# A change to a kernel

A Trainium2 kernel in raw Bass. Each change is traced through the code before it is run; then its result is given, and at the end why.

## The inputs

From the reference program:

~~~python
D_MODEL = 1024
BATCH = 1
SEQ = 512
DEPTH = 2
DEC_BATCH = 8
DEC_SEQ = 8
PAST_LEN = 4096
PAGE_SIZE = 128
D_MIX = D_MODEL
D_HALF = D_MIX // 2
LRU_HEADS = 8
LRU_HEAD_DIM = D_HALF // LRU_HEADS
LRU_CONV = 4
RG_C = 8.0
SC_CONV = 3
FFN_CONV = 3
D_FF = 2816
N_IN = 5 * D_HALF
EPS = 1e-6
kernel_name = "hybrid_rglru_shortconv_convffn_step"
_drawn_inputs = setup_inputs
def setup_inputs(seed: int = 0) -> dict:
    key = jax.random.key(seed)
    ks = iter(jax.random.split(key, 40))
    nrm = lambda shape, s: jax.random.normal(next(ks), shape, jnp.float32) * s
    d = {}
    d["x_prompt"] = nrm((BATCH, SEQ, D_MODEL), 1.0)
    d["x_sample"] = nrm((DEC_BATCH, DEC_SEQ, D_MODEL), 1.0)
    d["c_prompt"] = nrm((BATCH, D_MODEL), 1.0)
    d["c_sample"] = nrm((DEC_BATCH, D_MODEL), 1.0)
    d["state_lru_h"] = nrm((DEPTH, DEC_BATCH, D_HALF), 0.5)
    d["state_lru_conv"] = nrm((DEPTH, DEC_BATCH, LRU_CONV - 1, D_HALF), 0.5)
    d["state_sc_conv"] = nrm((DEPTH, DEC_BATCH, SC_CONV - 1, D_HALF), 0.5)
    d["state_ffn_conv"] = nrm((DEPTH, DEC_BATCH, FFN_CONV - 1, D_FF), 0.5)
    d["w_ada"] = nrm((DEPTH, D_MODEL, 6 * D_MODEL), 0.5 * D_MODEL ** -0.5)
    d["b_ada"] = nrm((DEPTH, 6 * D_MODEL), 0.01)
    d["norm1_g"] = 1.0 + nrm((DEPTH, D_MODEL), 0.01)
    d["norm2_g"] = 1.0 + nrm((DEPTH, D_MODEL), 0.01)
    d["w_in"] = nrm((DEPTH, D_MODEL, N_IN), D_MODEL ** -0.5)
    d["lru_conv_w"] = nrm((DEPTH, LRU_CONV, D_HALF), LRU_CONV ** -0.5)
    d["lru_conv_b"] = nrm((DEPTH, D_HALF), 0.01)
    d["lru_wa"] = nrm((DEPTH, LRU_HEADS, LRU_HEAD_DIM, LRU_HEAD_DIM), LRU_HEAD_DIM ** -0.5)
    d["lru_ba"] = nrm((DEPTH, D_HALF), 0.01)
    d["lru_wx"] = nrm((DEPTH, LRU_HEADS, LRU_HEAD_DIM, LRU_HEAD_DIM), LRU_HEAD_DIM ** -0.5)
    d["lru_bx"] = nrm((DEPTH, D_HALF), 0.01)
    u = jax.random.uniform(next(ks), (DEPTH, D_HALF), jnp.float32, 0.9, 0.999)
    a0 = u ** (1.0 / RG_C)
    d["lru_lambda"] = jnp.log(a0) - jnp.log1p(-a0)
    d["sc_conv_w"] = nrm((DEPTH, SC_CONV, D_HALF), SC_CONV ** -0.5)
    d["w_out"] = nrm((DEPTH, D_MIX, D_MODEL), D_MIX ** -0.5)
    d["ffn_w_up"] = nrm((DEPTH, D_MODEL, 2 * D_FF), D_MODEL ** -0.5)
    d["ffn_conv_w"] = nrm((DEPTH, FFN_CONV, D_FF), FFN_CONV ** -0.5)
    d["ffn_w_down"] = nrm((DEPTH, D_FF, D_MODEL), D_FF ** -0.5)
    d["final_g"] = 1.0 + nrm((D_MODEL,), 0.01)
    return d
def setup_inputs(seed=0):
    import zlib
    import numpy as np
    out = dict(_drawn_inputs(seed))
    spreads = {}
    factors = {'norm1_g': 3.772,
     'norm2_g': 26.719,
     'lru_ba': 43.319,
     'lru_bx': 30.467,
     'final_g': 31.062,
     'lru_conv_b': 4.554}
    for name, (base, spread) in spreads.items():
        noise = np.random.default_rng([zlib.crc32(name.encode()), seed]).standard_normal(out[name].shape)
        drawn = base * np.exp(spread * noise) if base else spread * noise
        out[name] = __import__('jax').numpy.asarray(drawn.astype(out[name].dtype))
    for name, factor in factors.items():
        out[name] = (out[name] * factor).astype(out[name].dtype)
    return out
~~~

## The kernel

This version passes the check below. Parts that the changes do not touch are left out, as marked.

~~~python
import math
from contextlib import ExitStack
import concourse.bass as bass
from concourse import mybir
F32 = mybir.dt.float32
F32R = mybir.dt.float32r
ALU = mybir.AluOpType
ACT = mybir.ActivationFunctionType
P = 128
EPS = 1e-6
RG_C = 8.0
def hybrid_trunk_kernel(nc, a, o):
    L, D = a["w_ada"].shape[:2]
    SEQ = a["x_prompt"].shape[1]
    NB, TS = a["x_sample"].shape[:2]
# ... lines 16 to 18 left out
    KX, KH, KF = D // P, DH // P, DFF // P
    HALF = (SEQ + NB * TS) // 2
    HP, HB = SEQ // 2, NB // 2
    HS = HALF - HP
# ... lines 23 to 25 left out
    PADW = SB0 + NB * SW
    NJ = 1 + NB
# ... lines 28 to 31 left out
    V_FW, V_SH, V_SLC, V_SSC, V_SF, V_SP, V_NSP, VN = 108, 174, 206, 302, 366, 718, 722, 726
    VT = [(0, 108, 4, 0), (1, 98, 4, 108), (2, 96, 4, 206), (3, 64, 4, 302),
# ... lines 34 to 42 left out
    TL, PL = 96, 48
    MOD_SH1, MOD_G1, MOD_SH2, MOD_SC2, MOD_G2 = 0, 16, 24, 32, 40
    MOD_SC1 = 8
    with ExitStack() as ctx:
# ... lines 47 to 53 left out
        def sem(name):
            return ctx.enter_context(nc.semaphore(name))
# ... lines 56 to 68 left out
        VEC = sb("vec", [P, L, VN])
        CUR = sb("vec_now", [P, VN])
        MOD = sb("mod", [P, 6 * KX, NJ])
        GS = sb("gain", [P, KX, NJ])
# ... lines 73 to 75 left out
        IDN = sb("ident", [P, P])
# ... lines 77 to 83 left out
        XTMP = sb("x_tmp", [P, 2, NST_])
        SEL = sb("fold", [P, NJ])
        WORK = sb("work", [P, 15 * PADW])
        def wk(i):
            return WORK[:, i * PADW:(i + 1) * PADW]
        CIN = [wk(0), wk(1)]
        XC = [wk(2 + c) for c in range(KH)]
        Z = [wk(6 + c) for c in range(KH)]
        TR, TI, TT = wk(10), wk(11), wk(12)
        HID = [wk(13), wk(14)]
        UC, GE = [wk(2), wk(3)], [wk(4), wk(5)]
        ACC = wk(2)[:, 0:TOK]
        SQ = [wk(11)[:, 0:TOK], wk(12)[:, 0:TOK]]
        RS0 = wk(2)[:, 0:TOK]
        SS = SMALL[:, 128:134]
        NHF = NH[:].rearrange("p k h n -> p (k h n)")
        SQX = [NHF[:, j * D:(j + 1) * D] for j in range(4)] + [AW[:, 0:D], AW[:, D:2 * D]]
        T1 = [wk(3)[:, 0:TOK], wk(5)[:, 0:TOK]]
        T1_HEAD = [wk(0)[:, 0:TOK], wk(1)[:, 0:TOK]]
        DIAG0 = WORK[:, 13 * PADW:13 * PADW + 6 * P].rearrange("p (i n) -> p i n", i=6)
        RS = [wk(4)[:, 0:HALF], wk(10)[:, 0:HALF]]
        NSR = WORK[:, 7 * PADW:7 * PADW + 6 * P].rearrange("p (i n) -> p i n", i=6)
        FGB = WORK[:, 0:D]
        XROW = WORK[:, 0:6 * D].rearrange("p (a n) -> p a n", a=6)
        VROW = WORK[:, 6 * D:6 * D + 15 * P].rearrange("p (a n) -> p a n", a=15)
        X_ORDER = [0, 1, 4, 2, 3, 5]
        def vrow(l, i):
            return i if l else (13 if i == 0 else 6 + i)
        YROW = [RAW[:, i // 2].rearrange("p k n -> p (k n)")[:, (i % 2) * D:(i % 2 + 1) * D] for i in range(4)] \
            + [AW[:, 0:D], AW[:, D:2 * D]]
        PS = ctx.enter_context(nc.psum_tensor("ps", [P, 8, 512], F32))
        B_R, B_I, B_MISC, B_ADA = 4, 5, 6, 7
        B_GATE = [B_R, B_I]
        def block_of(q):
            return slice(q * HD, (q + 1) * HD)
        def halves(t):
            return t[:, 0:TOK].rearrange("p (h n) -> p h n", h=2)
        def pr(t3):
            return t3[:, :, 0:HP]
# ... lines 123 to 126 left out
        def spad(t):
            return t[:, SB0:PADW].rearrange("p (b n) -> p b n", b=NB)
        def sp4(t):
            return t[:, SB0:PADW].rearrange("p (h b n) -> p h b n", h=2, b=HB)[:, :, :, PADS:SW]
# ... lines 131 to 134 left out
        def token_tiles():
            return [(i, i // 2, (i % 2) * P, P) if i < 4 else (i, i - 4, HP, HS) for i in range(6)]
        def half_tiles(h):
            return [(t0, w, 3 * h + t0 // P) for _, hh, t0, w in token_tiles() if hh == h]
        def turned(i):
            return PS[:, 2 * (i % 3):2 * (i % 3) + 2, :].rearrange("p b (q n) -> p (b q) n", n=P)
        def scaled_rows(m):
            return T1_HEAD if m == 1 else T1
        def stat_bank(m, h):
            return PS[:, 2 if m == 2 * L + 1 and h else B_R + h, 400:406]
        def acc_of(h):
            return halves(ACC)[:, h]
        def k_pair(t, p, h):
            return t[:, 2 * p:2 * p + 2, h, :]
        def pair_and_half(m, j):
            return (j // 2, j % 2) if m == 1 else (j % 4, j // 4)
        Y_ORDER = [0, 1, 4, 2, 3, 5]
        Y_BANK = [6, 4, 6, 0, 4, 6]
        tile_done = sem("tile_done")
        half_done, norm_p = sem("half_done"), sem("norm_p")
        half_free = [sem("half_free0"), sem("half_free1")]
# ... lines 156 to 162 stand in the diff
        blk_full, gate_done, gate_read, xc_ready = sem("blk_full"), sem("gate_done"), sem("gate_read"), sem("xc_ready")
        lru_act, m2_ready, scan_ready = sem("lru_act"), sem("m2_ready"), sem("scan_ready")
        conv_out, gelu_out = sem("conv_out"), sem("gelu_out")
        lru_prod, prod_hi, mid_ready = sem("lru_prod"), sem("prod_hi"), sem("mid_ready")
        norm_f, norm_hi, norm_ready = sem("norm_f"), sem("norm_hi_ready"), sem("norm_ready")
        x_ready, sq_ready, acc_ready = sem("x_ready"), sem("sq_ready"), sem("acc_ready")
        stat_done, std_ready, diag_ready, rs_done = sem("stat_done"), sem("std_ready"), sem("diag_ready"), sem("rs_done")
        ns_ready, ns_rows, ns_out, ns_stored = sem("ns_ready"), sem("ns_rows"), sem("ns_out"), sem("ns_stored")
        dve_step, act_step, pool_step = sem("dve_step"), sem("act_step"), sem("pool_step")
        c_in, ident_ready = sem("c_in"), sem("ident_ready")
        x_in = [sem(f"x_in{i}") for i in range(6)]
        c_cols, c_sig, c_ready, v_cols, v_ready = sem("c_cols"), sem("c_sig"), sem("c_ready"), sem("v_cols"), sem("v_ready")
        x_cols, lam_e = sem("x_cols"), sem("lam_e")
        x_moved = sem("x_moved")
        fg_in, y_cols, y_rows, y_out = sem("fg_in"), sem("y_cols"), sem("y_rows"), sem("y_out")
        first_full = [sem(f"first_full{b}") for b in range(4)]
        first_used, first_rows, first_cols, first_mod = sem("first_used"), sem("first_rows"), sem("first_cols"), sem("first_mod")
        head_hi, head_lo, rs_copied, lam_ready = sem("head_hi"), sem("head_lo"), sem("rs_copied"), sem("lam_ready")
        v_first, v_in = sem("v_first"), [sem(f"v_in{l}") for l in range(L)]
        t1_ready, ns_read = sem("t1_ready"), sem("ns_read")
        NVEC, NFIRST = 16, 9
# ... lines 184 to 187 left out
            return l * TL + t + 5
        def read(l, t):
            return l * (TL // 2) + t // 2 + 2
        def vectors(engine, l, part, landed):
            def rows(name):
                return a[name][l].rearrange("(k p) -> k p", p=P)
            fs = a["state_ffn_conv"][l].rearrange("b k (c p) -> (b k c) p", p=P)
            for i, r, src in (
                    (0, V_BADA, rows("b_ada")), (0, V_N1, rows("norm1_g")), (0, V_N2, rows("norm2_g")),
                    (0, V_CW, a["lru_conv_w"][l].rearrange("k (c p) -> (k c) p", p=P)),
                    (0, V_CB, rows("lru_conv_b")), (0, V_BA, rows("lru_ba")), (0, V_BX, rows("lru_bx")),
                    (0, V_LAM, rows("lru_lambda")),
                    (0, V_SW, a["sc_conv_w"][l].rearrange("k (c p) -> (k c) p", p=P)),
                    (1, 0, a["ffn_conv_w"][l].rearrange("k (c p) -> (k c) p", p=P)),
                    (1, V_SH - V_FW, a["state_lru_h"][l].rearrange("b (c p) -> (b c) p", p=P)),
                    (2, 0, a["state_lru_conv"][l].rearrange("b k (c p) -> (b k c) p", p=P)),
# ... lines 204 to 219 stand in the diff
                sp.dma_start(RAW[:, s, 0:src.shape[1], :], src).then_inc(raw_full[s], 16)
            def first_block(b):
                if b >= 2:
                    sp.wait_ge(first_used, b - 1)
                ada0 = a["w_ada"][0].rearrange("(k p) c -> p k c", p=P)
                for j in range(2):
                    c0 = j * D + 256 * b
                    sp.dma_start(FIRST[b % 2][:, :, j, :], ada0[:, :, c0:c0 + 256]).then_inc(first_full[b], 16)
            def load_rows(part, s):
                src = a["w_in"][0, :, 256 * s:256 * s + 256].rearrange("(k p) c -> p k c", p=P)
                k = slice(0, KX // 2) if part == 0 else slice(KX // 2, KX)
                sp.dma_start(RAW[:, s, k, :], src[:, k, :]).then_inc(raw_full[s] if part else raw_rows[s], 16)
            first_block(0)
            load_rows(0, 0)
            load_rows(0, 1)
            first_block(1)
# ... lines 236 to 239 left out
            vectors(sp, 0, slice(NFIRST, None), v_in[0])
            for l in range(L):
# ... lines 242 to 251 left out
                for g, K in enumerate(GROUPS):
                    f0 = sum(GROUPS[:g])
                    with sp.Fori(0, K // 2) as q:
# ... lines 255 to 265 left out
            sp.wait_ge(lo_done, L * PL + 2)
            sp.dma_start(FGB, a["final_g"].rearrange("(u n) -> u n", u=1).broadcast_to([P, D])).then_inc(fg_in, 16)
            ys = o["y_sample"].rearrange("b t n -> (b t) n")
            for j, y in enumerate(Y_ORDER):
                i, h, t0, w = token_tiles()[y]
                sp.wait_ge(y_rows, j + 1)
                dst = o["y_prompt"][0, i * P:(i + 1) * P, :] if i < 4 else ys[h * HS:(h + 1) * HS, :]
                sp.dma_start(dst, YROW[i][0:w, :]).then_inc(y_out, 16)
            sp.wait_ge(y_out, 16 * 6)
        @block.gpsimd
        def _(pool):
            pool.sem_inc(ns_stored, 1)
            nc.gpsimd.memset(IDN[:], 0.0).then_inc(pool_step, 1)
            pool.wait_ge(pool_step, 1)
            nc.gpsimd.affine_select(out=IDN[:], in_=IDN[:], compare_op=ALU.not_equal, fill=1.0, base=0,
                                    pattern=[[-1, P]], channel_multiplier=1).then_inc(ident_ready, 1)
# ... lines 282 to 287 stand in the diff
                pool.wait_ge(ada_slices, n + 1)
                pool.dma_start(AW[:], a["w_ada"].rearrange("l (k p) c -> (l k) p c", p=P)
                               [bass.ds(chunk, 1), :, r * 2048:(r + 1) * 2048]
                               .rearrange("o p c -> p (o c)")).then_inc(ada_w_full, 16)
            pool.wait_ge(pool_step, 2)
            pool.wait_ge(first_full[3], 32)
            for l in range(1, L):
                vectors(pool, l, slice(None), v_in[l])
            for l in range(L):
                pool.wait_ge(gate_done, l * 8 + 1)
                for m, w in enumerate(("lru_wa", "lru_wx")):
                    for q in range(2):
                        src = a[w][l:l + 1].rearrange("o (c q) i j -> q i (o c) j", q=2)[q]
                        pool.dma_start(BLK[q * HD:(q + 1) * HD, m, :, q * HD:(q + 1) * HD], src).then_inc(blk_full, 16)
                for i, (lr, r) in enumerate(ada_rounds(l)):
                    with pool.Fori(0, KX) as k:
# ... lines 304 to 313 left out
        def _(pe):
            T = nc.tensor
# ... lines 316 to 320 left out
            def chunk(i, s, k, xh, xl, start, stop):
                r, c = i // 2, (i % 2) * P
                for h in range(2):
                    out = PS[:, 2 * s + h, 0:HALF]
                    T.matmul(out, WH[:, r, k, c:c + P], xh[:, k, h, :], start=start, stop=False)
                    T.matmul(out, WH[:, r, k, c:c + P], xl[:, k, h, :], start=False, stop=False)
                    last = T.matmul(out, WL[:, r, k, c:c + P], xh[:, k, h, :], start=False, stop=stop)
# ... lines 328 to 337 left out
            def half_chunk(i, s, k, h, xh, xl):
                r, c, out = i // 2, (i % 2) * P, PS[:, 2 * s + h, 0:HALF]
                T.matmul(out, WH[:, r, k, c:c + P], xh[:, k, h, :], start=(k == 0), stop=False)
                T.matmul(out, WH[:, r, k, c:c + P], xl[:, k, h, :], start=False, stop=False)
                return T.matmul(out, WL[:, r, k, c:c + P], xh[:, k, h, :], start=False, stop=(k == KX - 1))
# ... lines 343 to 377 left out
            def ada_slice(n, k):
                pe.wait_ge(ada_w_full, (n - KX) * 16 + 16)
                for g in range(4):
                    last = T.matmul(PS[32 * g:32 * g + 32, B_ADA, :], CT[:, k, :], AW[:, g * 512:(g + 1) * 512],
                                    start=(k == 0), stop=(k == KX - 1))
                last.then_inc(ada_slices, 1)
            def first_product(b):
# ... lines 385 to 387 left out
                for r in range(2):
                    for g in range(4):
                        last = T.matmul(PS[32 * g:32 * g + 32, B_ADA, :], CT[:, 4 * r + g, :],
# ... lines 391 to 393 left out
            def first_turn(b):
# ... lines 395 to 397 left out
                for q in range(4):
                    last = T.matmul(PS[:, B_MISC, 16 * q:16 * q + NJ], ADS[:, q * P:(q + 1) * P], SEL[:], start=True, stop=True)
                last.then_inc(first_cols, 1)
            def ada_turn(m):
                pe.wait_ge(ada_rows_ready, m)
                for q in range(4):
                    last = T.transpose(PS[:, B_MISC, q * P:(q + 1) * P], ADS[:, q * P:(q + 1) * P], IDN[:])
                last.then_inc(ada_cols_done, 1)
            def norm_stats(m, h):
                pe.wait_ge(acc_ready, m * 2 + (h - 1))
                for t0, w, c in half_tiles(h):
                    last = T.matmul(stat_bank(m, h)[0:w, c:c + 1], acc_of(h)[:, t0:t0 + w], AVG[:, 0:1],
                                    start=True, stop=True)
                last.then_inc(stat_done, 1)
            def norm_mean(m, h):
                pe.wait_ge(acc_ready, m * 2 + (h - 1))
                T.matmul(PS[:, B_R + h, 0:HALF], AVG[:], acc_of(h), start=True, stop=True).then_inc(stat_done, 1)
            def norm_spread(m, h):
                pe.wait_ge(diag_ready, h + 1)
                for t0, w, c in half_tiles(h):
                    last = T.matmul(PS[:, B_R + h, t0:t0 + w], ONE[0:w, :], DIAG0[0:w, c, 0:w],
# ... lines 419 to 434 left out
            T.transpose(PS[:, B_MISC, 0:72], VROW[0:72, 14, :], IDN[0:72, 0:72]).then_inc(c_cols, 1)
            def x_tile(j):
                i, h, t0, w = token_tiles()[X_ORDER[j]]
                pe.wait_ge(x_in[i], 16)
                if j >= 3:
                    pe.wait_ge(x_moved, j - 2)
                for k in range(KX):
                    last = T.transpose(turned(j)[:, k, 0:w], XROW[0:w, i, k * P:(k + 1) * P], IDN[0:w, 0:w])
                last.then_inc(x_cols, 1)
            def keep_busy(n):
                for _ in range(n):
                    T.matmul(PS[:, B_ADA, 0:P], AVG[:], AVG[:], start=True, stop=True)
            def first_part(k, h, tiles):
                for i in tiles:
                    half_chunk(i, i, k, h, NH, NL)
            keep_busy(6)
# ... lines 451 to 459 stand in the diff
            norm_spread(1, 0)
            pe.wait_ge(rs_copied, 1)
            x_tile(5)
# ... lines 463 to 472 stand in the diff
                first_part(k, 0, (0, 1))
            pe.wait_ge(lo_half, 1)
            for k in range(2):
                first_part(k, 0, (2,))
            first_product(1)
            pe.wait_ge(norm_ready, 2)
            first_part(0, 1, (0, 1, 2))
            first_turn(1)
            first_part(1, 1, (0, 1, 2))
            first_product(2)
            first_three(2, 2)
            first_three(3)
            first_product(3)
            first_three(4, 3)
            first_three(5)
            first_three(6)
            pe.wait_ge(first_mod, 4)
            pe.wait_ge(v_in[0], 16 * (NVEC - NFIRST))
            for i, n, b, c in VT[1:]:
                last = T.transpose(PS[:, b + 2, c:c + n], VROW[0:n, vrow(0, i), :], IDN[0:n, 0:n])
            last.then_inc(v_cols, 1)
            first_three(7)
            pe.wait_ge(v_ready, 3)
# ... lines 496 to 499 left out
            def y_part(j, ks):
                i, h, t0, w = token_tiles()[Y_ORDER[j]]
                for k in ks:
                    last = T.transpose(PS[0:w, Y_BANK[j] + k // 4, (k % 4) * P:(k % 4 + 1) * P], X[:, k, h, t0:t0 + w], IDN[:])
# ... lines 504 to 506 left out
            for l in range(L):
# ... lines 508 to 520 left out
                for t in range(4, T_WOUT + 4):
# ... lines 522 to 532 left out
                    if l == 0 and t == 5:
                        pe.wait_ge(v_in[1], 16 * NVEC)
                        pe.wait_ge(psum_free[0], 3)
                        for i, n, b, c in VT:
                            last = T.transpose(PS[:, b, c:c + n], VROW[0:n, vrow(1, i), :], IDN[0:n, 0:n])
                        last.then_inc(v_cols, 1)
                    if t in (9, 11, 13, 15):
                        c = (t - 9) // 2
                        if l == 0 and t == 9:
                            pe.wait_ge(v_ready, 5)
# ... lines 543 to 549 left out
                        for m in range(2):
                            for q in range(2):
                                rows, out = block_of(q), block_of(q ^ m)
                                T.matmul(PS[out, B_GATE[q], :], BLK[rows, m, c, q * HD:(q + 1) * HD], XC[c][rows, PADS:SB0],
                                         start=True, stop=True)
                        for m in range(2):
                            T.matmul(PS[:, B_MISC, m * NST_:(m + 1) * NST_], BLK[:, m, c, :],
# ... lines 557 to 579 left out
                for g, K in enumerate(GROUPS):
# ... lines 581 to 585 left out
                    with pe.Fori(0, 2 if g < 2 else 1) as q:
                        for i in range(4):
                            tile(l * PL + q * 2 + T_DN[g] // 2, i, MH, ML, range(K),
                                 (mid_ready, l * 30 + made) if i == 0 else None)
                            if g == 2 and i == 1:
# ... lines 591 to 593 left out
                                for j, (c0, n) in enumerate(NST):
                                    last = T.transpose(PS[0:n, B_MISC if j < 4 else B_R, (j % 4) * P:(j % 4 + 1) * P],
                                                       NS[:, c0:c0 + n], IDN[:])
# ... lines 597 to 611 left out
                if (h, i, k) == (1, 2, KX - 1):
                    pe.wait_ge(y_rows, 1)
                    y_tile(2)
            half_tiles_of_last_four((L - 1) * PL + T_DN[2] // 2 + 2, L * 2 + 1, after_last)
            pe.wait_ge(psum_free[0], read(L - 1, T_DN[2] + KX - 2))
            pe.wait_ge(x_ready, L * 24 - 1)
            y_part(3, range(KX - 1))
            pe.wait_ge(y_rows, 2)
            y_part(4, range(KX - 1))
            norm_stats(L * 2 + 1, 1)
            for j in (3, 4):
                y_part(j, [KX - 1]).then_inc(y_cols, 1)
            pe.wait_ge(y_rows, 3)
            y_tile(5)
        @block.scalar
        def _(act):
# ... lines 628 to 634 stand in the diff
                act.wait_ge(tile_done, l * TL + q * 4 + (2 * n + 2))
                A(WH[:, s], RAW[:, s], ACT.Copy).then_inc(hi_done, 1)
            def split_halves(l, n, part):
                s = n % 2
                if part == 0:
                    act.wait_ge(raw_full[s], l * (8 * PL) + 16 * (n // 2 + 1))
                    act.wait_ge(tile_done, l * TL + (2 * n + 2))
                    A(WH[:, s, 0:KX // 2], RAW[:, s, 0:KX // 2], ACT.Copy).then_inc(hi_half, 1)
                else:
                    A(WH[:, s, KX // 2:KX], RAW[:, s, KX // 2:KX], ACT.Copy).then_inc(hi_done, 1)
            def first_row(b):
                act.wait_ge(first_used, b + 1)
                if b:
                    act.wait_ge(first_cols, b)
                A(ADS[:], PS[:, B_ADA, :], ACT.Copy).then_inc(first_rows, 1)
            def ada_rows(m):
                act.wait_ge(ada_slices, m * 8 + 1)
                act.wait_ge(ada_cols_done, m - 1)
                A(ADS[:], PS[:, B_ADA, :], ACT.Copy).then_inc(ada_rows_ready, 1)
            def std(m, h):
                act.wait_ge(stat_done, m * 2 + (h - 1))
                A(STD[:, 3 * h:3 * h + 2], stat_bank(m, h)[:, 3 * h:3 * h + 2], ACT.Sqrt, bias=EPST[:])
                A(STD[0:HS, 3 * h + 2:3 * h + 3], stat_bank(m, h)[0:HS, 3 * h + 2:3 * h + 3], ACT.Sqrt,
                  bias=EPST[0:HS, :]).then_inc(std_ready, 1)
            def root_mean(m, h):
                act.wait_ge(stat_done, m * 2 + (h - 1))
                A(RS[h], PS[:, B_R + h, 0:HALF], ACT.Sqrt, bias=EPST[:]).then_inc(std_ready, 1)
            def square(e, i):
                act.wait_ge(x_ready, e * 12 + (i + 1))
                if i < 4:
                    A(halves(SQ[i % 2]), X[:, i], ACT.Square).then_inc(sq_ready, 1)
                else:
                    h = (i - 4) // 4
                    A(halves(SQ[i % 2])[:, h], X[:, 4 + i % 4, h], ACT.Square).then_inc(sq_ready, 1)
# ... lines 669 to 675 stand in the diff
                    k = 2 * p + e
                    ins = A(f[:, e, 0:HP], t[:, e, 0:HP], ACT.Identity, scale=GS[:, k, 0:1], bias=MOD[:, sh + k, 0:1])
                ins.then_inc(norm_p, 1)
                act.wait_ge(norm_p, n + 1)
                act.wait_ge(norm_f, n + 1)
                A(k_pair(NH, p, h), f, ACT.Copy).then_inc(norm_hi, 1)
            def end_and_norm(l, e, split0, split1, sh, between):
                m = e + 2
                for i in range(4, 8):
                    square(e, i)
                root_mean(m, 0)
                square(e, 8)
                norm_round(m, sh, 0)
                split(*split0)
                square(e, 9)
                norm_round(m, sh, 1)
# ... lines 692 to 702 left out
            A(SMALL[:, 0:72], PS[:, B_MISC, 0:72], ACT.Sigmoid).then_inc(c_sig, 1)
            act.preload_act_table(ACT.Sqrt)
            act.wait_ge(dve_step, 2)
            def token_squares(j):
                i, h, t0, w = token_tiles()[X_ORDER[j]]
                act.wait_ge(x_in[i], 16)
                c = 3 * h + t0 // P
                ins = A(SQX[j][0:w], XROW[0:w, i, :], ACT.Square, accum_out=SS[0:w, c:c + 1])
                if t0 == HP:
                    ins.then_inc(sq_ready, 1)
                    act.wait_ge(sq_ready, h + 1)
                    A(STD[:, 3 * h:3 * h + 2], SS[:, 3 * h:3 * h + 2], ACT.Sqrt, bias=EPST[:], scale=1.0 / D)
                    A(STD[0:HS, c:c + 1], SS[0:HS, c:c + 1], ACT.Sqrt, bias=EPST[0:HS, :], scale=1.0 / D).then_inc(std_ready, 1)
            def spread_row(h):
                act.wait_ge(rs_done, h + 1)
                A(halves(RS0)[:, h], PS[:, B_R + h, 0:HALF], ACT.Copy).then_inc(rs_copied, 1)
            for j in range(5):
# ... lines 720 to 732 stand in the diff
            head_split(1, 0)
            norm_round(1, MOD_SH1, 1)
            for b in range(1, 4):
                first_row(b)
                if b == 2:
                    head_split(0, 1)
                    head_split(1, 1)
                for h in range(2):
                    norm_round(1, MOD_SH1, 2 * b + h)
            act.wait_ge(v_cols, 2)
            A(VEC[:, 0, 108:366], PS[:, B_MISC, 108:366], ACT.Copy).then_inc(v_ready, 1)
            A(VEC[:, 0, 366:718], PS[:, B_ADA, 0:352], ACT.Copy).then_inc(v_ready, 1)
            for l in range(L):
                split(l, 2)
                for c in range(KH):
# ... lines 748 to 750 left out
                    A(pp(CIN[c % 2]), pr(slot(c)), ACT.Copy)
                    A(sp4(CIN[c % 2]), sm(slot(c)), ACT.Copy).then_inc(psum_free[c % 2], 1)
                split(l, 3)
                act.wait_ge(ns_stored, l + 1)
                for c in range(KH):
                    act.wait_ge(tile_done, done(l, T_CS + c))
                    A(pp(Z[c]), pr(slot(c % 2)), ACT.Copy)
                    A(sp4(Z[c]), sm(slot(c % 2)), ACT.Copy).then_inc(psum_free[c % 2], 1)
                    if c == 1:
                        split(l, 4)
                if l == 0:
                    act.wait_ge(v_cols, 3)
                    A(VEC[:, 1, 0:366], PS[:, B_R, 0:366], ACT.Copy).then_inc(v_ready, 1)
                    A(VEC[:, 1, 366:718], PS[:, B_I, 0:352], ACT.Copy).then_inc(v_ready, 1)
                    act.wait_ge(v_ready, 5)
                    for j in range(L):
                        A(SMALL[:, 80 + 4 * j:84 + 4 * j], VEC[:, j, V_LAM:V_LAM + 4], ACT.Abs).then_inc(act_step, 1)
# ... lines 768 to 770 left out
                def gates(c):
# ... lines 772 to 776 left out
                    for m, (row, v) in enumerate(((TR, V_BA), (TI, V_BX))):
# ... lines 778 to 781 left out
                        A(spad(row)[:, :, PADS:SW], PS[:, B_MISC, m * NST_:(m + 1) * NST_].rearrange("p (b t) -> p b t", t=TS),
# ... lines 783 to 789 left out
                def sc_round(c):
                    act.wait_ge(psum_free[c % 2], read(l, T_BS + c))
                    A(MH[:, 4 + c], halves(HID[c % 2]), ACT.Copy).then_inc(prod_hi, 1)
# ... lines 793 to 812 left out
                for c in range(KH):
# ... lines 814 to 821 left out
                    A(MH[:, c], halves(HID[c % 2]), ACT.Copy).then_inc(prod_hi, 1)
# ... lines 823 to 837 left out
                def up_quad(g, q, made, v_slot):
                    if v_slot == 0:
                        split(l, T_UP[g] // 2 + 1, q)
                    for e in range(2):
                        act.wait_ge(tile_done, l * TL + q * 4 + (T_UP[g] + e + 5))
                        A(pp(CIN[e]), pr(slot(e)), ACT.Copy)
                        A(sp4(CIN[e]), sm(slot(e)), ACT.Copy).then_inc(psum_free[e], 1)
# ... lines 845 to 848 left out
                    for e in range(2):
                        act.wait_ge(psum_free[e], l * PL + q * 2 + (T_UP[g] // 2 + 3))
                        A(MH[:, bass.ds(q * 2 + e, 1)].rearrange("p o h n -> p (o h) n"), halves(HID[e]), ACT.Copy)\
                            .then_inc(prod_hi, 1)
                made = 0
                for g, K in enumerate(GROUPS):
# ... lines 855 to 865 left out
                    else:
# ... lines 867 to 872 left out
                        for i, (c0, n) in enumerate(NST):
                            A(NSR[0:n, i, :], PS[0:n, B_MISC if i < 4 else B_R, (i % 4) * P:(i % 4 + 1) * P],
                              ACT.Copy).then_inc(ns_read, 1)
# ... lines 876 to 885 left out
        def _(dve):
# ... lines 887 to 903 left out
            def split_half(m, l, n, part):
                s, k = n % 2, slice(0, KX // 2) if part == 0 else slice(KX // 2, KX)
# ... lines 906 to 908 left out
            def low(dst_lo, src, hi, signal):
                V.tensor_tensor(dst_lo, src, hi.bitcast(F32), ALU.subtract).then_inc(signal, 1)
            def product(row, g2, g4, src, signal):
                V.tensor_tensor(pr(halves(row)), g2, pr(src), ALU.mult)
                V.tensor_tensor(sm(halves(row)), g4, sm(src), ALU.mult).then_inc(signal, 1)
            def modulation(m, c0, bias):
                dve.wait_ge(ada_cols_done, m)
                out = MOD[:, c0:c0 + 16, :].rearrange("p (g q) j -> p g q j", g=4)
                src = PS[:, B_MISC, :].rearrange("p (q g j) -> p g q j", q=4, g=4)[:, :, :, 0:NJ]
                b = bias.rearrange("p (g q u) -> p g q u", g=4, u=1).broadcast_to([P, 4, 4, NJ])
                V.tensor_tensor(out, src, b, ALU.add).then_inc(mod_ready, 1)
            def gains(c0, v):
                step(V.tensor_scalar(GS[:], MOD[:, c0:c0 + KX, :], 1.0, None, ALU.add))
                g = CUR[:, v:v + KX].rearrange("p (k u) -> p k u", u=1).broadcast_to([P, KX, NJ])
                step(V.tensor_tensor(GS[:], GS[:], g, ALU.mult))
# ... lines 924 to 935 left out
            def rstd(m, h):
# ... lines 937 to 939 left out
                if m == 1:
                    V.tensor_tensor(DIAG0[:, c:c + 3], IDN[:].rearrange("p (u n) -> p u n", u=1).broadcast_to([P, 3, P]),
                                    RST[:, c:c + 3].rearrange("p (i u) -> p i u", u=1).broadcast_to([P, 3, P]),
                                    ALU.mult).then_inc(diag_ready, 1)
# ... lines 944 to 949 left out
            def scaled(m, j, rs):
                n, (p, h) = m * 8 - 8 + j, pair_and_half(m, j)
                factor = rs[h].rearrange("p (u n) -> p u n", u=1).broadcast_to([P, 2, HALF])
                V.tensor_tensor(halves(scaled_rows(m)[j % 2]), k_pair(X, p, h), factor, ALU.mult).then_inc(t1_ready, 1)
                dve.wait_ge(t1_ready, n + 1)
            def sample_part(m, sh, j):
                p, h = pair_and_half(m, j)
                f, t = sm(halves(HID[j % 2])), sm(halves(scaled_rows(m)[j % 2]))
                step(V.tensor_tensor(f, t, seqs(GS, p, h), ALU.mult))
                V.tensor_tensor(f, f, seqs(MOD[:, sh:sh + KX], p, h), ALU.add).then_inc(norm_f, 1)
            def norm_low(m, j):
                p, h = pair_and_half(m, j)
                dve.wait_ge(norm_hi, m * 8 - 8 + j + 1)
                low(k_pair(NL, p, h), halves(HID[j % 2]), k_pair(NH, p, h), norm_ready)
            def normalise(m, sh, h, fill):
                scaled(m, 4 * h, RS)
                for p in range(5):
                    if p < 4:
                        sample_part(m, sh, 4 * h + p)
                    if p:
                        norm_low(m, 4 * h + p - 1)
# ... lines 971 to 973 left out
            def residual(wait, s, xm, mod, free, signal=None):
                dve.wait_ge(tile_done, wait)
                V.scalar_tensor_tensor(out=pr(xm), in0=pr(slot(s)), scalar=mod(0, 1), in1=pr(xm),
                                       op0=ALU.mult, op1=ALU.add)
                tmp = XTMP[:, s].rearrange("p (h b t) -> p h b t", h=2, t=TS)
                V.tensor_tensor(tmp, sm(slot(s)), perseq(mod(1, NJ)), ALU.mult).then_inc(psum_free[s], 1)
# ... lines 980 to 985 left out
            def half_residual(l, e, t, c, i):
# ... lines 987 to 992 left out
                V.scalar_tensor_tensor(out=x[:, 0:HP], in0=PS[:, 2 * s + h, 0:HP], scalar=MOD[:, c + mm, 0:1], in1=x[:, 0:HP],
                                       op0=ALU.mult, op1=ALU.add)
                tmp = XTMP[:, s].rearrange("p (h b t) -> p h b t", h=2, t=TS)[:, h]
                gate = MOD[:, c + mm, 1 + h * HB:1 + (h + 1) * HB].rearrange("p (b u) -> p b u", u=1).broadcast_to([P, HB, TS])
                ins = V.tensor_tensor(tmp, PS[:, 2 * s + h, HP:HALF].rearrange("p (b t) -> p b t", t=TS), gate, ALU.mult)
# ... lines 998 to 1003 left out
                xs = x[:, HP:HALF].rearrange("p (b t) -> p b t", t=TS)
                V.tensor_tensor(xs, xs, tmp, ALU.add).then_inc(x_ready, 1)
# ... lines 1006 to 1036 left out
            def conv3(out, row, w):
                step(V.tensor_scalar(out[:, PADS:], row[:, PADS:], w(2), None, ALU.mult))
                for k in range(2):
                    ins = V.scalar_tensor_tensor(out=out[:, PADS:], in0=row[:, k + 1:PADW - 2 + k], scalar=w(k),
                                                 in1=out[:, PADS:], op0=ALU.mult, op1=ALU.add)
                    if k == 0:
                        step(ins)
                return ins
            step(V.memset(CT[:], 0.0))
            step(V.memset(STD[:], 1.0))
            dve.wait_ge(c_sig, 1)
            step(V.tensor_tensor(CT[:, :, 0], PS[:, B_MISC, 0:8], SMALL[:, 0:8], ALU.mult))
            V.tensor_tensor(CT[:, :, 1:NJ], PS[:, B_MISC, 8:72].rearrange("p (b k) -> p k b", k=KX),
                            SMALL[:, 8:72].rearrange("p (b k) -> p k b", k=KX), ALU.mult).then_inc(c_ready, 1)
            V.tensor_tensor(SEL[:], IDN[:, 0:NJ], IDN[:, 32:32 + NJ], ALU.add).then_inc(dve_step, 1)
            step.n += 1
            dve.wait_ge(dve_step, step.n)
            for g in (2, 3):
                step(V.tensor_tensor(SEL[:], SEL[:], IDN[:, 32 * g:32 * g + NJ], ALU.add))
            def move_tile(j):
                i, h, t0, w = token_tiles()[X_ORDER[j]]
                dve.wait_ge(x_cols, j + 1)
# ... lines 1059 to 1065 stand in the diff
            rstd(1, 1)
            def head_low(s, part):
                k = slice(0, KX // 2) if part == 0 else slice(KX // 2, KX)
                dve.wait_ge(*((hi_done, s + 1) if part else ((hi_half, 1) if s else (head_hi, 1))))
                V.tensor_tensor(WL[:, s, k], RAW[:, s, k], WH[:, s, k].bitcast(F32), ALU.subtract)\
                    .then_inc(lo_done if part else (lo_half if s else head_lo), 1)
            def first_modulation(b):
                dve.wait_ge(first_cols, b + 1)
                out = MOD[:, 0:2 * KX, :].rearrange("p (s k) j -> p s k j", s=2)[:, :, 2 * b:2 * b + 2, :]
                src = PS[:, B_MISC, 0:64].rearrange("p (s e j) -> p s e j", s=2, e=2)[:, :, :, 0:NJ]
                bias = VEC[:, 0, 0:2 * KX].rearrange("p (s k u) -> p s k u", s=2, u=1)[:, :, 2 * b:2 * b + 2, :]\
                    .broadcast_to([P, 2, 2, NJ])
                V.tensor_tensor(out, src, bias, ALU.add).then_inc(first_mod, 1)
                dve.wait_ge(first_mod, b + 1)
# ... lines 1080 to 1086 stand in the diff
            scaled(1, 0, rs0)
            dve.wait_ge(v_ready, 1)
# ... lines 1089 to 1097 stand in the diff
            norm_low(1, 1)
            for b in range(1, 4):
                first_modulation(b)
                sample_part(1, MOD_SH1, 2 * b)
                if b == 2:
                    head_low(0, 1)
                scaled(1, 2 * b + 1, rs0)
                sample_part(1, MOD_SH1, 2 * b + 1)
                norm_low(1, 2 * b)
                if b == 2:
                    head_low(1, 1)
                if b < 3:
                    scaled(1, 2 * b + 2, rs0)
                norm_low(1, 2 * b + 1)
            dve.wait_ge(v_ready, 3)
            step(V.tensor_copy(CUR[:, 0:V_SP], VEC[:, 0, 0:V_SP]))
# ... lines 1114 to 1117 left out
            def softplus():
# ... lines 1119 to 1125 left out
                step(V.tensor_tensor(Zs, E, Q, ALU.mult))
                step(V.tensor_tensor(Z2, Zs, Zs, ALU.mult))
                step(V.tensor_scalar(Q, Z2, 1.0 / 17, None, ALU.mult))
                for d in (15, 13, 11, 9, 7, 5, 3):
                    step(V.scalar_tensor_tensor(out=Q, in0=Q, scalar=1.0 / d, in1=Z2, op0=ALU.add, op1=ALU.mult))
                step(V.scalar_tensor_tensor(out=Q, in0=Q, scalar=1.0, in1=Zs, op0=ALU.add, op1=ALU.mult))
                for l in range(L):
                    m0, q0 = M0[:, 4 * l:4 * l + 4], Q[:, 4 * l:4 * l + 4]
                    step(V.tensor_scalar(m0, VEC[:, l, V_LAM:V_LAM + 4], -1.0, 0.0, ALU.mult, ALU.max))
                    step(V.scalar_tensor_tensor(out=m0, in0=q0, scalar=2.0, in1=m0, op0=ALU.mult, op1=ALU.add))
                    step(V.tensor_scalar(VEC[:, l, V_SP:V_SP + 4], m0, RG_C, None, ALU.mult))
                    step(V.tensor_scalar(VEC[:, l, V_NSP:V_NSP + 4], m0, -RG_C, None, ALU.mult))
                V.tensor_copy(CUR[:, V_SP:VN], VEC[:, 0, V_SP:VN]).then_inc(lam_ready, 1)
            for l in range(L):
# ... lines 1140 to 1143 left out
                for c in range(KH):
# ... lines 1145 to 1151 left out
                    step(V.tensor_scalar(out, row[:, PADS:], cw[3], CUR[:, V_CB + c:V_CB + c + 1], ALU.mult, ALU.add))
                    for k in range(3):
                        ins = V.scalar_tensor_tensor(out=out, in0=row[:, k:PADW - 3 + k], scalar=cw[k], in1=out,
                                                     op0=ALU.mult, op1=ALU.add)
# ... lines 1156 to 1168 left out
                def c_times_h(c):
# ... lines 1170 to 1172 left out
                    V.tensor_tensor(pp(Z[c]), pp(Z[c]), pr(slot(s)), ALU.mult)
                    V.tensor_tensor(sp4(Z[c]), sp4(Z[c]), sm(slot(s)), ALU.mult).then_inc(psum_free[s], 1)
# ... lines 1175 to 1178 left out
                def lru_m2(c):
                    dve.wait_ge(lru_act, l * 8 + (2 * c + 1))
                    step(V.tensor_tensor(CIN[1][:, PADS:], TR[:, PADS:], TR[:, PADS:], ALU.mult))
                    V.scalar_tensor_tensor(out=TT[:, PADS:], in0=CIN[1][:, PADS:], scalar=1.0, in1=TT[:, PADS:],
                                           op0=ALU.add, op1=ALU.mult).then_inc(m2_ready, 1)
                    step(V.tensor_tensor(TI[:, PADS:], TI[:, PADS:], XC[c][:, PADS:], ALU.mult))
                def lru_scan(c):
                    dve.wait_ge(lru_act, l * 8 + (2 * c + 2))
                    step(V.tensor_tensor(TI[:, PADS:], TI[:, PADS:], TT[:, PADS:], ALU.mult))
# ... lines 1188 to 1191 left out
                    V.tensor_tensor_scan(XC[c][:, PADS:], TR[:, PADS:], TI[:, PADS:], 0.0, ALU.mult, ALU.add)\
# ... lines 1193 to 1261 left out
                if l < L - 1:
                    step(V.tensor_copy(BNEXT[:], VEC[:, l + 1, 0:16]))
# ... lines 1264 to 1290 left out
                for g, K in enumerate(GROUPS):
# ... lines 1292 to 1318 left out
                    else:
# ... lines 1320 to 1322 left out
                        if l < L - 1:
                            step(V.tensor_copy(CUR[:], VEC[:, l + 1, :]))
# ... lines 1325 to 1336 left out
            def y_row(j):
                i, h, t0, w = token_tiles()[Y_ORDER[j]]
                dve.wait_ge(y_cols, j + 1)
                V.scalar_tensor_tensor(out=YROW[i][0:w].rearrange("p (b n) -> p b n", b=2),
                                       in0=PS[0:w, Y_BANK[j]:Y_BANK[j] + 2, :],
                                       scalar=RST[0:w, 3 * h + t0 // P:3 * h + t0 // P + 1],
                                       in1=FGB[0:w].rearrange("p (b n) -> p b n", b=2),
                                       op0=ALU.mult, op1=ALU.mult).then_inc(y_rows, 1)
# ... lines 1345 to 1363 left out
_INS = ["x_prompt", "x_sample", "c_prompt", "c_sample", "state_lru_h", "state_lru_conv", "state_sc_conv",
# ... lines 1365 to 1367 left out
def kernel(**inputs):
# ... lines 1369 to 1376 left out
    L, DB, _, DH = inputs["state_lru_conv"].shape
    DFF = inputs["state_ffn_conv"].shape[3]
    shapes = [inputs["x_prompt"].shape, inputs["x_sample"].shape]
# ... lines 1380 to 1386 left out
~~~

## The check

Each version is built for the chip and then run in the instruction-level simulator with its race detector on. The run must end, and the outputs must be finite and agree with the reference within bounds. A version can fail by a data race, a semaphore race, a deadlock, NaN or inf, wrong values, a read of memory that it has not written, or a refusal by the build. The simulator fills memory that was never written with NaN and refuses most reads of bytes that still belong to an earlier tile. The race detector takes semaphore waits and drains, with what follows from them, as order. Queue order serves between TensorE's matmuls and transposes, except in the row-tile case below; on another engine it does not order a compute instruction's write after an earlier compute instruction's read, whatever the distance. It also counts as data races, when nothing orders them, two engines on one PSUM bank and 32-partition quadrant, reads included; two matmuls from different row tiles of one tiling mode into one bank and quadrant; and two Pool instructions in which different Q7 cores both read or both write the same 16 partitions, the cores being counted from each operand's start partition. A wait on an engine's compute instruction covers its earlier compute instructions. Most reads of SBUF or PSUM bytes last written under another tensor's name are refused, padding included.

## Change 1, to the kernel above

~~~diff
--- before.py
+++ after.py
@@ -156,7 +156,7 @@
         hi_half, lo_half = sem("hi_half"), sem("lo_half")
         psum_free = [sem("psum_free0"), sem("psum_free1")]
         raw_full = [sem("raw_full0"), sem("raw_full1")]
-        raw_rows = [sem("raw_rows0"), sem("raw_rows1")]
+        raw_rows, gain_ready = [sem("raw_rows0"), sem("raw_rows1")], sem("gain_ready")
         hi_done, lo_done = sem("hi_done"), sem("lo_done")
         ada_w_full, ada_slices = sem("ada_w_full"), sem("ada_slices")
         ada_rows_ready, ada_cols_done, mod_ready = sem("ada_rows_ready"), sem("ada_cols_done"), sem("mod_ready")
@@ -204,16 +204,18 @@
                     (3, 0, a["state_sc_conv"][l].rearrange("b k (c p) -> (b k c) p", p=P)),
                     (4, 0, fs[0:128]), (5, 0, fs[128:256]), (6, 0, fs[256:352]))[part]:
                 engine.dma_start(VROW[r:r + src.shape[0], vrow(l, i), :], src).then_inc(landed, 16)
+        def x_load(engine, j):
+            i, h, t0, w = token_tiles()[X_ORDER[j]]
+            xs = a["x_sample"].rearrange("b t n -> (b t) n")
+            src = a["x_prompt"][0, i * P:(i + 1) * P, :] if i < 4 else xs[h * HS:(h + 1) * HS, :]
+            engine.dma_start(XROW[0:w, i, :], src).then_inc(x_in[i], 16)
         @block.sync
         def _(sp):
             for r, src in ((0, a["c_prompt"]), (8, a["c_sample"])):
                 src = src.rearrange("b (k p) -> (b k) p", p=P)
                 sp.dma_start(VROW[r:r + src.shape[0], 14, :], src).then_inc(c_in, 16)
-            xs = a["x_sample"].rearrange("b t n -> (b t) n")
-            for y in X_ORDER:
-                i, h, t0, w = token_tiles()[y]
-                src = a["x_prompt"][0, i * P:(i + 1) * P, :] if i < 4 else xs[h * HS:(h + 1) * HS, :]
-                sp.dma_start(XROW[0:w, i, :], src).then_inc(x_in[i], 16)
+            for j in range(0, 6):
+                x_load(sp, j)
             def load(p, s, src):
                 src = src.rearrange("o (k p) c -> p (o k) c", p=P)
                 sp.wait_ge(lo_done, p + 1)
@@ -282,6 +284,7 @@
             nc.gpsimd.memset(ONE[:], 1.0).then_inc(ident_ready, 1)
             nc.gpsimd.memset(AVG[:], 1.0 / D).then_inc(ident_ready, 1)
             nc.gpsimd.memset(EPST[:], EPS).then_inc(ident_ready, 1)
+            vectors(pool, 0, slice(0, NFIRST), v_first)
             nc.gpsimd.memset(BLK[:], 0.0).then_inc(pool_step, 1)
             def ada_load(n, l, r, k):
                 chunk = l * KX + k
@@ -451,9 +454,6 @@
             for j in range(3):
                 x_tile(j)
             pe.wait_ge(c_ready, 1)
-            pe.wait_ge(v_first, 16 * NFIRST)
-            n = VT[0][1]
-            T.transpose(PS[:, B_MISC, 0:n], VROW[0:n, vrow(0, 0), :], IDN[0:n, 0:n]).then_inc(v_cols, 1)
             for j in (3, 4):
                 x_tile(j)
             pe.wait_ge(x_moved, 3)
@@ -463,10 +463,13 @@
             keep_busy(4)
             pe.wait_ge(x_moved, 6)
             norm_spread(1, 1)
+            pe.wait_ge(v_first, 16 * NFIRST)
+            n = VT[0][1]
+            T.transpose(PS[:, B_MISC, 0:n], VROW[0:n, vrow(0, 0), :], IDN[0:n, 0:n]).then_inc(v_cols, 1)
             first_product(0)
             pe.wait_ge(v_ready, 1)
             first_turn(0)
-            keep_busy(16)
+            keep_busy(14)
             pe.wait_ge(norm_ready, 1)
             pe.wait_ge(head_lo, 1)
             for k in range(2):
@@ -628,7 +631,6 @@
             A = nc.scalar.activation
             act.sem_inc(ada_rows_ready, 1)
             act.preload_act_table(ACT.Sigmoid)
-            vectors(act, 0, slice(0, NFIRST), v_first)
             def split(l, n, q=0):
                 s = n % 2
                 act.wait_ge(raw_full[s], l * (8 * PL) + q * 16 + 16 * (n // 2 + 1))
@@ -669,7 +671,9 @@
             def norm_round(m, sh, j):
                 n, (p, h) = m * 8 - 8 + j, pair_and_half(m, j)
                 f, t = (halves(r[j % 2]) for r in (HID, scaled_rows(m)))
-                act.wait_ge(*((norm_f if m == 1 else t1_ready), n + 1))
+                if m == 1:
+                    act.wait_ge(gain_ready, p + 1)
+                act.wait_ge(t1_ready, n + 1)
                 if j >= 2:
                     act.wait_ge(norm_ready, n - 1)
                 for e in range(2):
@@ -720,13 +724,13 @@
                 token_squares(j)
             spread_row(0)
             token_squares(5)
-            act.wait_ge(v_cols, 1)
-            A(VEC[:, 0, 0:108], PS[:, B_MISC, 0:108], ACT.Copy).then_inc(v_ready, 1)
             def head_split(s, part):
                 k = slice(0, KX // 2) if part == 0 else slice(KX // 2, KX)
                 act.wait_ge((raw_full if part else raw_rows)[s], 16)
                 A(WH[:, s, k], RAW[:, s, k], ACT.Copy).then_inc(hi_done if part else (hi_half if s else head_hi), 1)
             spread_row(1)
+            act.wait_ge(v_cols, 1)
+            A(VEC[:, 0, 0:108], PS[:, B_MISC, 0:108], ACT.Copy).then_inc(v_ready, 1)
             first_row(0)
             head_split(0, 0)
             norm_round(1, MOD_SH1, 0)
@@ -1059,7 +1063,6 @@
                 V.tensor_copy(X[:, :, h, t0:t0 + w], turned(j)[:, :, 0:w]).then_inc(x_moved, 1)
             for j in range(3):
                 move_tile(j)
-            dve.wait_ge(v_cols, 1)
             rstd(1, 0)
             for j in range(3, 6):
                 move_tile(j)
@@ -1080,7 +1083,8 @@
                 gain = GS[:, 2 * b:2 * b + 2, :]
                 step(V.tensor_scalar(gain, MOD[:, MOD_SC1 + 2 * b:MOD_SC1 + 2 * b + 2, :], 1.0, None, ALU.add))
                 g = VEC[:, 0, V_N1 + 2 * b:V_N1 + 2 * b + 2].rearrange("p (k u) -> p k u", u=1).broadcast_to([P, 2, NJ])
-                step(V.tensor_tensor(gain, gain, g, ALU.mult))
+                V.tensor_tensor(gain, gain, g, ALU.mult).then_inc(gain_ready, 1)
+                dve.wait_ge(gain_ready, b + 1)
             rs0 = [halves(RS0)[:, h] for h in range(2)]
             dve.wait_ge(x_moved, 6)
             dve.wait_ge(rs_copied, 1)
@@ -1089,9 +1093,9 @@
             first_modulation(0)
             sample_part(1, MOD_SH1, 0)
             head_low(0, 0)
+            norm_low(1, 0)
             dve.wait_ge(rs_copied, 2)
             scaled(1, 1, rs0)
-            norm_low(1, 0)
             sample_part(1, MOD_SH1, 1)
             head_low(1, 0)
             scaled(1, 2, rs0)
~~~

### Trace

**Step 1. The hunks in order.**
- Semaphores: adds `gain_ready`.
- `x_load` helper; sync loads all six x tiles in `X_ORDER`, as before, into `XROW` with `x_in[i]`.
- Pool: `vectors(pool, 0, slice(0, NFIRST), v_first)` is added before the `BLK` memset. Nine DMAs write `VROW[.., vrow(0,0), :]`.
- PE: the `v_first` wait and the transpose of `VROW[0:n, vrow(0,0), :]` into `B_MISC` move from after `c_ready` to after `norm_spread(1, 1)`. `keep_busy(16)` becomes 14.
- Act: its `vectors` call is removed.
- Act `norm_round`: for m == 1 the first `norm_f` wait becomes `gain_ready >= p+1`, then `t1_ready >= n+1`.
- Act: the `v_cols` wait and the copy to `VEC[:, 0, 0:108]` move behind `spread_row(1)`.
- DVE: `dve.wait_ge(v_cols, 1)` before `rstd(1, 0)` is removed.
- DVE: the gain multiply increments `gain_ready`, and DVE waits on it.
- DVE: `norm_low(1, 0)` moves before the `rs_copied >= 2` wait and `scaled(1, 1, rs0)`.

**Step 2. x loads and semaphore totals.** `range(0, 6)` over `X_ORDER` gives the same six sources, destinations and `x_in[i]` counts. `v_first` still receives nine increments of 16, so the PE wait for `16 * NFIRST` = 144 is the full count. Pool issues DMAs legally, with no cast. These lines are sound by themselves.

**Step 3. Do the new waits form a cycle?** Act needs `v_cols >= 1` after `spread_row(1)`, which needs `rs_done >= 2`. PE gives that in `norm_spread(1, 1)` and then reaches the transpose, which depends on Pool's DMAs only. Act copies and raises `v_ready` to 1; PE goes on to `first_turn(0)`; DVE passes `v_ready >= 1`. `first_modulation(0)` needs `first_cols >= 1`, which follows from `first_row(0)` on act and `first_turn(0)`. Act's `norm_round(.., 0)` needs `gain_ready >= 1`, raised inside `first_modulation(0)`, and `t1_ready >= 1` from `scaled(1, 0, rs0)`, issued earlier. `norm_low(1, 0)` needs `norm_hi >= 1`; act reaches it after `head_split(0, 0)`, with `norm_f >= 1` from `sample_part(.., 0)`. `head_low(0, 0)` needs `head_hi`, which act issues before `norm_round`. No cycle appears among the printed lines.

**Step 4. `norm_round` without the early `norm_f` wait.** At j = 0, p = 0 and `gain_ready >= 1` covers GS and, through `first_mod`, MOD columns for k = 0, 1. At j = 3, p = 1 needs 2, raised in `first_modulation(1)`. At j = 7, p = 3 needs 4, raised by b = 3. The prompt part of `HID[j%2]` was last read by `norm_low(j-2)`; `norm_ready >= n-1` covers it (j = 2 needs 1). The sample part goes to different columns. The later `norm_f >= n+1` still stands before the full copy to `NH`. This closes.

**Step 5. T1 buffers after the DVE reorder.** `scaled(1, 2, rs0)` rewrites `T1_HEAD[0]`, which act read in round 0; `norm_low(1, 0)` waits for `norm_hi >= 1` before it, which follows that read. `scaled(1, 1, rs0)` writes the other buffer, after `rs_copied >= 2`. Closed.

**Step 6. What did the removed `dve.wait_ge(v_cols, 1)` protect?** It stood directly before `rstd(1, 0)`, whose printed part writes `DIAG0[:, c:c + 3]`. Addresses in WORK are needed. The conv uses `out[:, PADS:]` against `row[:, k:PADW - 3 + k]`, so PADS = 3. `sp4` takes `PADS:SW` as TS = 8 columns, so SW = 11. `XC[c][rows, PADS:SB0]` holds the 512 prompt tokens, so SB0 = 515. `PADW = SB0 + NB * SW` = 515 + 88 = 603.
- `DIAG0` starts at 13 · 603 = 7839 and is 768 long: 7839..8607.
- `VROW` starts at 6 · 1024 = 6144 and is 1920 long: 6144..8064.
- `vrow(0, 0)` is 13, so that row block is 6144 + 1664 = 7808..7936.
- Block 14 (the c vectors) is 7936..8064.

`DIAG0` for h = 0 (c = 0, three blocks) is 7839..8223 on all 128 partitions. It covers 97 of the 128 columns of VROW block 13, on the partitions 0 to 107 that the nine DMAs fill, and all of block 14.

**Step 7. Is block 14 safe?** PE's transpose raises `c_cols`; act's Sigmoid raises `c_sig`; DVE waits `c_sig >= 1` long before `rstd`. The line count here covers block 14.

**Step 8. Is block 13 safe?** Its writers are the Pool DMAs with `v_first`. The only printed wait on `v_first` is PE's, which now follows `norm_spread(1, 1)`. Before `rstd(1, 0)` DVE passes `c_sig` and `x_cols` for three tiles; the stats reach it through act's `std_ready`, which depends on `x_in` and the squares. None of these waits for the vector DMAs. Lines 937 to 939 inside `rstd` are left out; a wait on `v_cols >= 1` there could not work, because PE now needs `diag_ready` twice before it raises `v_cols`.

So DVE's write of 7839..7936 and the DMA writes of the same bytes are unordered. The Trainium skill's DMA page says the completion semaphore at its full count is what shows that a DMA's data has landed; nobody on the DVE side holds it. PE's `norm_spread(1, 0)` read of `DIAG0[0:w, 0, 0:w]` is likewise unordered with the DMAs.

**Step 9. What of the values?** PE's transpose follows `diag_ready`, so DVE's write is always before that read. If the DMA landed first, the transpose reads diagonal entries in place of b_ada, norm1_g and the rest in 97 of 128 columns. If the DMA landed late, it damages the diagonal for `norm_spread`. Either order gives wrong numbers, finite at least in the first case. The race stands whichever order occurs.

**Step 10. PSUM for the moved transpose.** It writes `B_MISC` (bank 6), columns 0:108. The earlier readers of that bank are the Sigmoid and DVE's CT products, covered by `c_ready`. `x_tile` uses banks 0 to 5. `first_turn(0)` waits `v_ready >= 1`. No conflict.

**Step 11. Weighing.** The unordered overlap of the `v_first` DMAs with `DIAG0`, and the destroyed vectors, come from the same removed wait. The race exists on every schedule and is met when the second of the two accesses is made, well before any output is compared. The forecast is a data race; wrong values would be the result if it were not reported.

Verdict before the run: it fails with a data race (chance of passing: 3 in 100).

### Result

The version failed with a data race.

~~~text
RaceCondition: Single-core race (core 0)
WRITE(work_78) without proper synchronization with prior op WRITE(work_78) that updates v_first to 16, but this WRITE only waited on v_first >= 0. The prior op is SDMA packets on SWDGE queue 0 (qPoolDynamic) engines 0,1,2,3,4,5,6,7,8,9,10,11,12,13,14,15 (#0 on engine 0).
Prior Instruction I-397 :  PL DMACopy out=[dt.float32@work_78_set+7808:[[9045, 48], [1, 128]]] in=[dt.float32@in_b_ada_set:[[128, 48], [1, 128]]] queue=qPoolDynamic mode=Copy oob_is_err=True cce_op=AluOpType.bypass single_packet=False ant_dge_precooked=False  update:S[v_first]+=16
Current Instruction I-8894 : DVE TensorTensor wait:S[dve_step]>=7 out=[dt.float32@work_78_set+7839:[[9045, 128], [1, 384]]] in=[dt.float32@ident_68_set:[[128, 128], [0, 3], [1, 128]], dt.float32@rstd_73_set:[[6, 128], [1, 3], [0, 128]]] op=AluOpType.mult  update:S[diag_ready]++1
~~~

## Trying a fix

Steps 6 and 8 found this fault: I-8894, the `DIAG0` write at 7839, meets I-397, the `b_ada` rows at 7808, with `v_first` >= 0. A repair must separate the bytes: a DVE wait on `v_cols` would deadlock, whereas columns 8064 upward are clear of `VROW`.

~~~diff
--- before.py
+++ after.py
@@ -101,5 +101,5 @@
         T1 = [wk(3)[:, 0:TOK], wk(5)[:, 0:TOK]]
         T1_HEAD = [wk(0)[:, 0:TOK], wk(1)[:, 0:TOK]]
-        DIAG0 = WORK[:, 13 * PADW:13 * PADW + 6 * P].rearrange("p (i n) -> p i n", i=6)
+        DIAG0 = WORK[:, 6 * D + 15 * P:6 * D + 21 * P].rearrange("p (i n) -> p i n", i=6)
         RS = [wk(4)[:, 0:HALF], wk(10)[:, 0:HALF]]
         NSR = WORK[:, 7 * PADW:7 * PADW + 6 * P].rearrange("p (i n) -> p i n", i=6)
~~~

`DIAG0` becomes 8064..8832, past `VROW` and inside the 9045 columns of `WORK`. It now reaches farther into `HID[1]`, but the first `HID` writes follow `first_cols`, which PE raises after both `norm_spread` calls. They also follow the transpose of block 13 through `v_ready`. No count changes. The remaining risk is a left-out user of columns 8607..8832, or another ordering that the removed DVE wait supplied; the printed lines show neither. Chance of passing: 88 in 100.

The patched version passed the check.

The run confirms that the moved `DIAG0` leaves no race that the check finds; it was not run on a chip. The patch cures the fault: the DMAs and DVE write separate bytes, and no wait is added. It gives up no overlap and no part of the change, only the use of columns 8607..8832 as free space until `HID[1]` is written. The try's "must separate the bytes" is too strong: putting the transpose of block 13 and the DVE wait on `v_cols` back in their old places would also order the accesses, but would take back that part of the change.

## Why change 1 failed

The deciding rule is that only the full completion count shows that a DMA's data has landed; the Trainium skill's "DMA: Bandwidth & Descriptors" gives it. Before the change, full `v_first` let PE transpose the rows, and `dve.wait_ge(v_cols, 1)` held `rstd(1, 0)` behind that.

A chip would be harmed too: if the DMAs land first, DVE overwrites vectors that PE has yet to transpose (not run).

The trace in hindsight. The forecast was right, and by the true cause. Steps 6 and 8 decided it, and their arithmetic recounts correctly.

Step 9 is false where it says "Either order gives wrong numbers". If the DMAs land after `norm_spread(1, 0)` has read the diagonal, the later transpose waits for `v_first` at 144 and reads correct vectors; `rstd(1, 1)` writes only from 8223 up.

Step 8 rested partly on left-out lines of `rstd`; the message settles them, showing no `v_first` order there. The pass of the patched version also settles, for the simulator, what step 3 left open over lines not printed.

To carry over. When a read of DMA-loaded staging rows is moved later, or another engine's wait on that read is dropped, compute the address range of every view that engine next writes in the same buffer. Where a range overlaps the rows, look for a remaining wait that covers both the landing of the DMA and its reader.
